# A change to a kernel

A Trainium2 kernel in Tile. Each change is traced through the code before it is run; then its result is given, and at the end why.

## The reference

~~~python
import jax, jax.numpy as jnp
from jax import lax
import numpy as np
D_MODEL = 1024
BATCH = 1
SEQ = 1024
DEPTH = 2
N_MIXERS = 2
N_ATTN_LAYERS = (DEPTH + 1) // 2
N_POOL_LAYERS = DEPTH // 2
GRID_W = 64
EPS = 1e-6
HEAD_DIM = 64
N_HEADS = D_MODEL // HEAD_DIM
N_KV_HEADS = 4
GQA_GROUP = N_HEADS // N_KV_HEADS
Q_BLOCK = 128
ROPE_THETA = 10000.0
ROPE_PAIRS = HEAD_DIM // 4
QKV_DIM = (N_HEADS + 2 * N_KV_HEADS) * HEAD_DIM
POOL_WINDOWS = (2, 4, 8, 16)
N_POOL_GROUPS = len(POOL_WINDOWS)
POOL_GROUP_W = D_MODEL // N_POOL_GROUPS
MEM_LEN = 256
X_HEADS = 4
X_HEAD_DIM = D_MODEL // X_HEADS
D_FF = 2816
CONV_W = 3
kernel_name = "hybrid_axial_gqa_pool_encoder"
def rmsnorm(x, gain):
    x32 = x.astype(jnp.float32)
    y = x32 * lax.rsqrt(jnp.mean(x32 * x32, axis=-1, keepdims=True) + EPS)
    return (y * gain.astype(jnp.float32)).astype(x.dtype)
def axial_rope_tables(seq_len):
    n_rows = seq_len // GRID_W
    row = jnp.repeat(jnp.arange(n_rows, dtype=jnp.float32), GRID_W)
    col = jnp.tile(jnp.arange(GRID_W, dtype=jnp.float32), n_rows)
    inv_freq = ROPE_THETA ** (-jnp.arange(ROPE_PAIRS, dtype=jnp.float32) / ROPE_PAIRS)
    ang = jnp.stack([row[:, None] * inv_freq, col[:, None] * inv_freq], axis=1)
    return jnp.cos(ang), jnp.sin(ang)
def apply_axial_rope(x, cos, sin):
    b, s, h, d = x.shape
    xs = x.astype(jnp.float32).reshape(b, s, h, 2, 2, ROPE_PAIRS)
    x1, x2 = xs[..., 0, :], xs[..., 1, :]
    c = cos[None, :, None]
    sn = sin[None, :, None]
    out = jnp.stack([x1 * c - x2 * sn, x2 * c + x1 * sn], axis=-2)
    return out.reshape(b, s, h, d).astype(x.dtype)
def axial_gqa_attention(h, w_qkv, q_gain, k_gain, w_o):
    b, s, _ = h.shape
    qkv = h @ w_qkv
    q_end = N_HEADS * HEAD_DIM
    k_end = q_end + N_KV_HEADS * HEAD_DIM
    q = qkv[..., :q_end].reshape(b, s, N_HEADS, HEAD_DIM)
    k = qkv[..., q_end:k_end].reshape(b, s, N_KV_HEADS, HEAD_DIM)
    v = qkv[..., k_end:].reshape(b, s, N_KV_HEADS, HEAD_DIM)
    q = rmsnorm(q, q_gain)
    k = rmsnorm(k, k_gain)
    cos, sin = axial_rope_tables(s)
    q = apply_axial_rope(q, cos, sin) * (HEAD_DIM ** -0.5)
    k = apply_axial_rope(k, cos, sin)
    n_blk = s // Q_BLOCK
    qb = q.reshape(b, n_blk, Q_BLOCK, N_KV_HEADS, GQA_GROUP, HEAD_DIM).transpose(1, 0, 3, 4, 2, 5)
    kt = k.transpose(0, 2, 1, 3)
    vt = v.transpose(0, 2, 1, 3)
    def attend_block(q_blk):
        scores = jnp.einsum('bkgqd,bksd->bkgqs', q_blk, kt).astype(jnp.float32)
        p = jax.nn.softmax(scores, axis=-1).astype(vt.dtype)
        return jnp.einsum('bkgqs,bksd->bkgqd', p, vt)
    o = lax.map(attend_block, qb)
    o = o.transpose(1, 0, 4, 2, 3, 5).reshape(b, s, N_HEADS * HEAD_DIM)
    return o @ w_o
def multiscale_pool_mixer(h, w_grp, scale):
    b, s, d = h.shape
    hg = h.astype(jnp.float32).reshape(b, s, N_POOL_GROUPS, POOL_GROUP_W)
    csum = jnp.concatenate(
        [jnp.zeros((b, 1, N_POOL_GROUPS, POOL_GROUP_W), jnp.float32), jnp.cumsum(hg, axis=1)], axis=1)
    t = jnp.arange(s)[:, None]
    win = jnp.array(POOL_WINDOWS, dtype=jnp.int32)[None, :]
    lo = jnp.clip(t - win // 2, 0, s)
    hi = jnp.clip(t + win - win // 2, 0, s)
    s_hi = jnp.take_along_axis(csum, hi[None, :, :, None], axis=1)
    s_lo = jnp.take_along_axis(csum, lo[None, :, :, None], axis=1)
    count = (hi - lo).astype(jnp.float32)[None, :, :, None]
    mixed = (s_hi - s_lo) / count - hg
    y = jnp.einsum('bsgc,gcd->bsgd', mixed, w_grp.astype(jnp.float32)).reshape(b, s, d)
    return (y * scale.astype(jnp.float32)).astype(h.dtype)
def memory_cross_attention(h, mem_n, w_q, w_kv, w_o):
    b, s, _ = h.shape
    m = mem_n.shape[1]
    q = (h @ w_q).reshape(b, s, X_HEADS, X_HEAD_DIM) * (X_HEAD_DIM ** -0.5)
    kv = mem_n @ w_kv
    k = kv[..., :D_MODEL].reshape(b, m, X_HEADS, X_HEAD_DIM)
    v = kv[..., D_MODEL:].reshape(b, m, X_HEADS, X_HEAD_DIM)
    scores = jnp.einsum('bshd,bmhd->bhsm', q, k).astype(jnp.float32)
    p = jax.nn.softmax(scores, axis=-1).astype(v.dtype)
    o = jnp.einsum('bhsm,bmhd->bshd', p, v).reshape(b, s, D_MODEL)
    return o @ w_o
def conv_gated_ffn(h, w_up, conv_w, conv_b, w_down):
    u = h @ w_up
    up = jnp.pad(u, ((0, 0), (1, 1), (0, 0)))
    u = up[:, :-2] * conv_w[0] + up[:, 1:-1] * conv_w[1] + up[:, 2:] * conv_w[2] + conv_b
    gate, val = u[..., :D_FF], u[..., D_FF:]
    return (jax.nn.silu(gate) * val) @ w_down
def setup_inputs(seed: int = 0) -> dict:
    key = jax.random.key(seed)
    ks = jax.random.split(key, 24)
    f32 = jnp.float32
    def nrm(k, shape, scale):
        return jax.random.normal(k, shape, f32) * scale
    def gain(k, shape):
        return 1.0 + 0.05 * jax.random.normal(k, shape, f32)
    na, nb = N_ATTN_LAYERS, N_POOL_LAYERS
    return {
        "x": nrm(ks[0], (BATCH, SEQ, D_MODEL), 1.0),
        "mem": nrm(ks[1], (BATCH, MEM_LEN, D_MODEL), 1.0),
        "attn_norm": gain(ks[2], (na, D_MODEL)),
        "attn_w_qkv": nrm(ks[3], (na, D_MODEL, QKV_DIM), D_MODEL ** -0.5),
        "attn_q_gain": gain(ks[4], (na, HEAD_DIM)),
        "attn_k_gain": gain(ks[5], (na, HEAD_DIM)),
        "attn_w_o": nrm(ks[6], (na, N_HEADS * HEAD_DIM, D_MODEL), (N_HEADS * HEAD_DIM) ** -0.5),
        "pool_norm": gain(ks[7], (nb, D_MODEL)),
        "pool_w": nrm(ks[8], (nb, N_POOL_GROUPS, POOL_GROUP_W, POOL_GROUP_W), POOL_GROUP_W ** -0.5),
        "pool_scale": gain(ks[9], (nb, D_MODEL)),
        "xattn_norm": gain(ks[10], (DEPTH, D_MODEL)),
        "mem_norm": gain(ks[11], (DEPTH, D_MODEL)),
        "xattn_w_q": nrm(ks[12], (DEPTH, D_MODEL, D_MODEL), D_MODEL ** -0.5),
        "xattn_w_kv": nrm(ks[13], (DEPTH, D_MODEL, 2 * D_MODEL), D_MODEL ** -0.5),
        "xattn_w_o": nrm(ks[14], (DEPTH, D_MODEL, D_MODEL), D_MODEL ** -0.5),
        "ffn_norm": gain(ks[15], (DEPTH, D_MODEL)),
        "ffn_w_up": nrm(ks[16], (DEPTH, D_MODEL, 2 * D_FF), D_MODEL ** -0.5),
        "ffn_conv_w": nrm(ks[17], (DEPTH, CONV_W, 2 * D_FF), CONV_W ** -0.5),
        "ffn_conv_b": nrm(ks[18], (DEPTH, 2 * D_FF), 0.02),
        "ffn_w_down": nrm(ks[19], (DEPTH, D_FF, D_MODEL), D_FF ** -0.5),
        "final_norm": gain(ks[20], (D_MODEL,)),
    }
def reference(x, mem, attn_norm, attn_w_qkv, attn_q_gain, attn_k_gain, attn_w_o,
              pool_norm, pool_w, pool_scale,
              xattn_norm, mem_norm, xattn_w_q, xattn_w_kv, xattn_w_o,
              ffn_norm, ffn_w_up, ffn_conv_w, ffn_conv_b, ffn_w_down,
              final_norm):
    ia = 0
    ib = 0
    for i in range(DEPTH):
        if i % N_MIXERS == 0:
            x = x + axial_gqa_attention(rmsnorm(x, attn_norm[ia]), attn_w_qkv[ia],
                                        attn_q_gain[ia], attn_k_gain[ia], attn_w_o[ia])
            ia += 1
        else:
            x = x + multiscale_pool_mixer(rmsnorm(x, pool_norm[ib]), pool_w[ib], pool_scale[ib])
            ib += 1
        x = x + memory_cross_attention(rmsnorm(x, xattn_norm[i]), rmsnorm(mem, mem_norm[i]),
                                       xattn_w_q[i], xattn_w_kv[i], xattn_w_o[i])
        x = x + conv_gated_ffn(rmsnorm(x, ffn_norm[i]), ffn_w_up[i], ffn_conv_w[i],
                               ffn_conv_b[i], ffn_w_down[i])
    return rmsnorm(x, final_norm)
_drawn_inputs = setup_inputs
def setup_inputs(seed=0):
    import zlib
    import numpy as np
    out = dict(_drawn_inputs(seed))
    spreads = {}
    factors = {'attn_norm': 8.0,
     'attn_q_gain': 8.0,
     'attn_k_gain': 8.0,
     'xattn_norm': 7.677,
     'mem_norm': 5.33,
     'ffn_conv_b': 9.59,
     'pool_norm': 3.791,
     'pool_scale': 3.934,
     'ffn_norm': 3.691}
    for name, (base, spread) in spreads.items():
        noise = np.random.default_rng([zlib.crc32(name.encode()), seed]).standard_normal(out[name].shape)
        drawn = base * np.exp(spread * noise) if base else spread * noise
        out[name] = __import__('jax').numpy.asarray(drawn.astype(out[name].dtype))
    for name, factor in factors.items():
        out[name] = (out[name] * factor).astype(out[name].dtype)
    return out
~~~

## The kernel

This version passes the check below. Parts that the changes do not touch are left out, as marked.

~~~python
from contextlib import ExitStack
from functools import partial
import numpy as np
import concourse.bass as bass
import concourse.tile as tile
from concourse import mybir
from concourse.masks import make_identity
F32 = mybir.dt.float32
F32R = mybir.dt.float32r
AF = mybir.ActivationFunctionType
OP = mybir.AluOpType
AX = mybir.AxisListType
P = 128
D = 1024
S = 1024
NT = S // P
NK = D // P
# ... lines 18 to 21 left out
NKV = 4
# ... lines 23 to 25 left out
MEM = 256
XH = 4
XHD = D // XH
FF = 2816
NF = FF // P
PAD = 8
PIECE = P - 2 * PAD
NPIECE = -(-S // PIECE)
LAST = S - (NPIECE - 1) * PIECE
# ... lines 35 to 38 left out
NQ = NF // 2 - 1
# ... lines 40 to 52 left out
    parts = []
    for w in WINDOWS:
        lo, hi = np.clip(t - w // 2, 0, S), np.clip(t + w - w // 2, 0, S)
        inside = (t[:, None] >= lo[None, :]) & (t[:, None] < hi[None, :])
        b = inside / (hi - lo)[None, :].astype(np.float64) - np.eye(S)
        first, last = np.zeros((P, PIECE)), np.zeros((P, LAST))
# ... lines 59 to 61 left out
    return np.ascontiguousarray(np.concatenate(parts, axis=1).astype(np.float32))
def skewed(n, *stages):
    for step in range(n + max(lag for lag, _ in stages)):
        for lag, stage in stages:
            if 0 <= step - lag < n:
                stage(step - lag)
class Slots:
    def __init__(self, tiles):
        self.tiles = tiles
        self.freed = {(i, h): 0 for i in range(len(tiles)) for h in range(2)}
        self.clock = 0
    def whole(self):
        return [i for i in range(len(self.tiles)) if (i, 0) in self.freed and (i, 1) in self.freed]
    def get(self):
        i = min(self.whole(), key=lambda i: max(self.freed[i, 0], self.freed[i, 1]))
        del self.freed[i, 0], self.freed[i, 1]
        return i
    def put(self, *slots):
        self.put_half(*((i, h) for i in slots for h in range(2)))
    def get_half(self):
# ... lines 82 to 87 stand in the diff
            self.freed[h] = self.clock
    def v(self, i, a):
        return self.tiles[i].rearrange("p (a b) -> p a b", a=a)
    def hv(self, h):
        return self.tiles[h[0]][:, h[1] * 1024:(h[1] + 1) * 1024]
# ... lines 93 to 99 stand in the diff
        self.room = {pool: [0.0] * n for pool, n in room.items()}
        self.ops, self.last, self.since, self.users, self.clock = [], {}, {}, {}, 0.0
        self.known, self.pools, self.ended = {}, {}, {}
    def add(self, kind, n, emit, reads=(), writes=(), take=(), uses=(), gives=None, late=None):
# ... lines 104 to 123 left out
    def hold(self, pool, key, ended=lambda: None):
        self.pools[key], self.ended[key] = pool, ended
# ... lines 126 to 136 left out
        uses = {k: len(ops) for k, ops in self.users.items()}
# ... lines 138 to 184 left out
class Seven:
    LO, HI = slice(0, 512), slice(512, 1024)
    def __init__(self, kn, w, columns, X, Xd, gain):
        self.kn, self.nc, self.R = kn, kn.nc, kn.R
        self.w, self.columns, self.X, self.Xd, self.gain = w, columns, X, Xd, gain
        self.H, self.raws, self.place, self.ops, self.bank, self.ps, self.r = {}, {}, {}, {}, {}, {}, {}
# ... lines 191 to 193 left out
    def norm(self, t):
        x = self.X[t]
        self.nc.vector.scalar_tensor_tensor(x, x, self.r.pop(t), self.gain, op0=OP.mult, op1=OP.mult)
    def turn(self, t):
        self.ps[t] = [self.kn.psB() for _ in range(2)]
        for b in range(NK):
            self.nc.tensor.transpose(self.ps[t][b // 4][:, b % 4 * P:(b % 4 + 1) * P],
                                     self.X[t][:, b * P:(b + 1) * P], self.kn.ident)
# ... lines 202 to 208 left out
        lo, hi = self.LO, self.HI
        src = {"T2": self.X[t][:, hi], "T3": self.X[t][:, lo], "T4": self.X[t - 1][:, hi]}[name]
# ... lines 211 to 214 left out
        nc, ps, lo, hi = self.nc, self.ps[t], self.LO, self.HI
# ... lines 216 to 222 left out
        nc, ps, lo, hi = self.nc, self.ps.pop(t), self.LO, self.HI
# ... lines 224 to 234 left out
        x, y, hi = self.X[t - 1], self.X[t], self.HI
        self.sub(e, x[:, hi], x[:, hi], y[:, hi])
    def load(self, f, j):
        c = self.columns(f)[j]
        src = self.w[:, c:c + P].rearrange("(k p) n -> p k n", p=P)
        self.nc.sync.dma_start(out=self.raws[f][j].rearrange("p (k n) -> p k n", k=NK), in_=src)
    def first_load(self, f, n):
        self.raws[f] = [self.kn.scr() for _ in range(n)]
        self.place[f] = [f"raw{f}{j}" for j in range(3)]
# ... lines 244 to 248 left out
    def block(self, f, name):
        j, h = self.AT[name]
        return self.raws[f][j][:, h * 512:(h + 1) * 512]
# ... lines 252 to 256 left out
    def high(self, f, name):
        h = self.ops[f, name] = self.R.get_half()
        self.kn.high(self.halves(h)[0], self.block(f, name))
    def low(self, f, name):
        self.kn.low(*self.halves(self.ops[f, name]), self.block(f, name))
# ... lines 262 to 265 left out
    PRODUCTS = {2: ("A12", "B21", "x", "g", 0), 1: ("A11", "B11", "z", "g", 0), 5: ("S1", "T1", "y", "v", 1),
# ... lines 267 to 269 left out
        R = self.R
        left, right, bank = self.PRODUCTS[n][:3]
# ... lines 272 to 281 left out
    def read(self, f, n, how):
        _, _, bank, name, h = self.PRODUCTS[n]
# ... lines 284 to 287 left out
        if how == "copy":
            self.nc.scalar.copy(out, p)
        else:
            self.nc.vector.tensor_tensor(out=out, in0=p, in1=out, op=OP.add)
# ... lines 292 to 303 stand in the diff
        for i, (n, t) in enumerate(steps):
            gemm(n, t)
            free(n, t)
# ... lines 307 to 319 left out
    def plan_rest(self, plan):
        X = lambda t, h: (f"X{t}", h)
        nc, lo, hi = self.nc, self.LO, self.HI
# ... lines 323 to 327 left out
        def sub(out, p, q, reads, writes, uses=(), late=None):
# ... lines 329 to 331 left out
        ps = lambda g: lambda: self.ps[t][g]
        at = lambda ap, h: lambda: ap[:, h]
        banks = [("turned", g) for g in range(2)]
# ... lines 335 to 351 left out
    def plan_load(self, plan, f, *js):
        for j in js:
            plan.add("load", 1, partial(self.load, f, j), (), [(self.place[f][j], h) for h in range(2)], uses=[self.place[f][j]])
# ... lines 355 to 367 left out
    def plan_product(self, plan, f, n, last):
        left, right, bank, name, h = self.PRODUCTS[n]
# ... lines 370 to 374 left out
        plan.add("product", 12, emit, [op] + [("H", right, t) for t in (1, 3, 5, 7)], [(bank, f)],
                 [("A" if bank == "x" else "B", (bank, f))] if fresh else (), [op] + ([] if fresh else [(bank, f)]),
                 ("half", 4) if last else None)
        u, new = (name, f), n in (2, 5)
        how = "add" if (u, h) in plan.last else "copy"
# ... lines 380 to 385 stand in the diff
        pool = lambda name, **k: ctx.enter_context(tc.tile_pool(name=name, bufs=1, **k))
        self.cst = pool("cst")
# ... lines 388 to 390 left out
        self.R = Slots([self.rp.tile([P, 2048], F32R, name=f"R{i}") for i in range(N_SLOTS)])
        nc = self.nc
        self.ident = self.cst.tile([P, P], F32, name="ident")
        make_identity(nc, self.ident)
        self.WT = {}
        self.mh = self.cst.tile([P, 8], F32, name="mh")
        nc.vector.memset(self.mh, -0.5)
    def psA(self):
        return self.ps.tile([P, 1024], F32, name="pA", bufs=self.banks[0])
    def psB(self):
        return self.ps.tile([P, 512], F32, name="pB", bufs=self.banks[1])
    def psum(self, name, *banks):
        self.banks = banks
        self.ps = self.tc.tile_pool(name=name, bufs=1, space=bass.MemoryType.PSUM, reuse_waits="tile")
        return self.ps
    def scr(self):
        return self.fp.tile([P, 1024], F32, name="scr", bufs=6)
    def stat(self, n, name):
        return self.st.tile([P, n], F32, name=name, bufs=4)
    def high(self, hi, src):
        self.nc.scalar.activation(hi, src, AF.Copy)
    def low(self, hi, lo, src):
        self.nc.vector.tensor_tensor(out=lo, in0=src, in1=hi.bitcast(F32), op=OP.subtract)
    def hi_lo(self, hi, lo, src, scale=None):
# ... lines 415 to 421 left out
    def load_w(self, hi, lo, src, a):
        rv = self.scr().rearrange("p (a b) -> p a b", a=a)
        self.nc.sync.dma_start(out=rv, in_=src)
        self.hi_lo(hi, lo, rv)
    def load_piece(self, w, c0, slots):
        src = w[:, c0:c0 + 256].rearrange("(k p) n -> p k n", p=P)
# ... lines 428 to 430 left out
    def stage_piece(self, w, c0, slots, gs=(0, 1)):
        src = w[:, c0:c0 + 256].rearrange("(k p) n -> p k n", p=P)
        h, l = (self.R_(s).rearrange("p (a b) -> p a b", a=8) for s in slots)
        parts = []
# ... lines 435 to 443 left out
        src = w[:, n * 512:(n + 1) * 512].rearrange("(k p) n -> p k n", p=P)
# ... lines 445 to 463 left out
    def row_rstd(self, x, junk=None):
        ss = self.stat(1, "ss")[:x.shape[0]]
        junk = self.psA() if junk is None else junk
        self.nc.scalar.activation(junk, x, AF.Square, accum_out=ss)
# ... lines 468 to 470 left out
        self.nc.vector.scalar_tensor_tensor(dst, x, r, gain, op0=OP.mult, op1=OP.mult)
# ... lines 472 to 478 left out
    def mm3(self, out, ah, al, bh, bl, start, stop, more=False):
# ... lines 480 to 483 left out
    def put_T(self, slots, t):
        def put(g, p):
            h, l = (self.R.v(s, 4)[:, :, (t % 4) * P:(t % 4 + 1) * P] for s in slots[2 * g:2 * g + 2])
            self.hi_lo(h, l, p)
        return put
# ... lines 489 to 516 stand in the diff
            hs[t] = self.scr()
            self.normed(X[t], gain, hs[t])
# ... lines 519 to 523 left out
    def attention(self):
        nc, R, a, tc = self.nc, self.R, self.a, self.tc
# ... lines 526 to 530 left out
        Q, prs, OT, sums = {}, {}, [], {}
        def scores(u):
            if u in prs:
# ... lines 534 to 540 stand in the diff
                for part in range(2):
                    nc.tensor.matmul(s[:, kh * 512:(kh + 1) * 512], q,
                                     R.v(K[part][kh], 4)[:, kv],
# ... lines 544 to 555 left out
        with tc.tile_pool(name="qk", bufs=1, reuse_waits="tile") as qk, self.psum("psq", 1, 6) as self.ps:
# ... lines 557 to 582 left out
            def lhs(t):
                return lambda k: self.blk(hT[t // 4], k, slice((t % 4) * P, (t % 4 + 1) * P))
# ... lines 585 to 637 left out
            def load(i):
                hs[i] = self.scr()
                nc.sync.dma_start(out=hs[i], in_=xin[i * P:(i + 1) * P, :])
# ... lines 641 to 724 left out
        self.ps = self.ctx.enter_context(self.psum("ps", 2, 4))
        with tc.tile_pool(name="at", bufs=1, reuse_waits="tile") as at:
# ... lines 727 to 733 left out
            def values(u):
# ... lines 735 to 751 left out
                if hh % 2:
                    hi, lo = (R.v(x, 8)[:, hh // 2] for x in OT[j])
# ... lines 754 to 758 left out
            skewed(len(units), (0, scores), (2, turn_p), (3, values))
            R.put(*V, *K[0], *K[1])
        return OT
# ... lines 762 to 802 stand in the diff
        self.load_piece(self.a["xattn_w_q"][i], c * 256, ws)
        return ws
    def cross_q(self, qT, c, half, ws, hT, ms=(0, 1)):
        R = self.R
        wh, wl = (R.v(s, 8) for s in ws)
        if not ms[0]:
            qT[c, half] = R.get()
        qv = R.tiles[qT[c, half]].rearrange("p (m i n) -> p m i n", m=2, i=2)
        for m in ms:
            p = self.psB()
            cols = slice(m * P, (m + 1) * P)
            for k in range(NK):
# ... lines 815 to 823 stand in the diff
            if c:
                ws = self.cross_piece(i, c)
            for half in range(2):
                if (c, half) not in qT:
                    self.cross_q(qT, c, half, ws, hT)
                    ahead()
# ... lines 830 to 851 stand in the diff
            p3 = pr.rearrange("p (h m) -> p h m", h=XH)
            rs = self.stat(4, "sum4")
            for h in range(XH):
                nc.scalar.activation(p3[:, h], s[:, h], AF.Exp, bias=nm[:, h:h + 1], accum_out=rs[:, h:h + 1])
            ri = self.stat(4, "inv4")
# ... lines 857 to 864 stand in the diff
            self.transposed(prs.pop(t), self.put_T(PT[t % 2], t // 2))
        def values(half, ms):
            pt = PT[half]
# ... lines 868 to 870 left out
            for m in ms:
                p = self.psB()
                cols = slice(m * P, (m + 1) * P)
# ... lines 874 to 883 left out
        for t in range(4):
            scores(2 * t + 1)
            turn(2 * t)
        values(0, (0, 1))
        turn(1)
# ... lines 889 to 904 stand in the diff
                return
# ... lines 906 to 918 stand in the diff
        c3 = cw[:2 * NF, :512].rearrange("p (j c) -> p j c", j=4)
        nc.sync.dma_start(out=c3[:, :3], in_=a["ffn_conv_w"][i].rearrange("j (f c) -> f j c", c=P))
        nc.sync.dma_start(out=c3[:, 3], in_=a["ffn_conv_b"][i].rearrange("(f c) -> f c", c=P))
        def turn():
            cp = self.psB()[:, :4 * 2 * NF].rearrange("p (j f) -> p j f", j=4)
            for j in range(4):
                nc.tensor.transpose(cp[:, j, :], c3[:, j, :], self.ident[:2 * NF, :2 * NF])
# ... lines 926 to 950 stand in the diff
        G = self.tc.dram_tile([2 * P, S], F32, name=f"G{i}")
        G7 = self.tc.dram_tile([NQ, P, 7 * 512], F32, name=f"Gs{i}")
        WT = self.WT.pop(i)
        C, fixed, half = {}, {}, U.half
        def taps(name, j):
            def centre(f):
# ... lines 957 to 1000 left out
        PLACE = ("A12", "A22", "S4", "S3", "A11", "S1", "S2")
# ... lines 1002 to 1008 left out
            def add(out, p, q, op, reads, writes, uses=()):
                plan.add("add", 512, lambda: nc.vector.tensor_tensor(out=out(), in0=p(), in1=q(), op=op), reads, writes,
                         uses=uses, late=late)
# ... lines 1012 to 1019 left out
        GA = {}
# ... lines 1021 to 1023 left out
            def fetch():
                GA[raw] = self.scr()
                nc.sync.dma_start(out=GA[raw][:, :w].rearrange("p (q c) -> p q c", c=256),
                                  in_=G7[qs[0]:qs[-1] + 1, :, at:at + 256].rearrange("q p c -> p q c"))
            def high():
                hs = GA[r, g, n] = [R.get_half(), R.get_half()]
                self.high(R.hv(hs[0])[:, :w], GA[raw][:, :w])
            def low():
                h, l = (R.hv(h)[:, :w] for h in GA[r, g, n])
                self.low(h, l, GA.pop(raw)[:, :w])
# ... lines 1034 to 1037 left out
        WD, raws = {}, {}
# ... lines 1039 to 1048 left out
            def high(n, j, h):
                x = WD[q, n] = R.get_half()
                self.high(U.halves(x)[0], raws[q, j][:, h * 512:(h + 1) * 512])
            def low(n, j, h):
                self.low(*U.halves(WD[q, n]), raws[q, j][:, h * 512:(h + 1) * 512])
# ... lines 1054 to 1061 left out
        banks = {}
# ... lines 1063 to 1085 left out
                def back(t=t):
                    X[t] = home[t]
                    nc.sync.dma_start(out=X[t], in_=Xd[t * P:(t + 1) * P, :])
# ... lines 1089 to 1099 left out
        hl, raw = {}, {}
        def plan_operand(plan, kind, f, late):
            o, parts = ("raw", kind, f), [("part", kind, f, j) for j in range(2)]
            def fetch():
                raw[kind, f] = self.scr()
                src = G[(f - 2 * NQ) * P:(f + 1 - 2 * NQ) * P, :] if kind == "g" else wd[f * P:(f + 1) * P, :]
                nc.sync.dma_start(out=raw[kind, f], in_=src)
            def high():
                hs = hl[kind, f] = [R.get_half(), R.get_half()]
                self.high(R.hv(hs[0]), raw[kind, f])
            def low():
                self.low(*(R.hv(h) for h in hl[kind, f]), raw.pop((kind, f)))
            plan.add("load", 1, fetch, [("G", f)] if kind == "g" else (), [o], [("scr", o)])
            plan.add("copy", 1024, high, [o], parts, [("half", None)] * 2, [o])
            plan.add("add", 1024, low, [o, *parts], parts, uses=[o], late=late)
        def main():
# ... lines 1116 to 1154 stand in the diff
                if n == 4:
                    plan_conv(plan, "v", f)
                    plan_gated(plan, f, {0: 4.0, 1: 8.0, 2: 12.0, NF - 2: 8.0, NF - 1: 4.0}.get(f, 14.0))
# ... lines 1158 to 1178 left out
        nc, R, a = self.nc, self.R, self.a
# ... lines 1180 to 1183 left out
        gain = self.st.tile([P, NK], F32, name="pgain")
# ... lines 1185 to 1199 left out
    def pool_mixer(self, X, wp, band, before, done, ready):
        nc, R, a = self.nc, self.R, self.a
        wh, wl = (R.v(s, 8) for s in wp)
        band = band[:, :4 * (2 * PIECE + LAST)].rearrange("p (w c) -> p w c", w=4)
        norm, hT = self.norm_into(X, self.bcast(a["xattn_norm"][1]))
        Y, mT = {}, {}
# ... lines 1206 to 1244 left out
        ws, parts = [], {}
        def load(g):
            if not g:
                ws.extend((R.get(), R.get()))
            parts[g], = self.stage_piece(a["xattn_w_q"][1], 0, ws, (g,))
        qT = {}
# ... lines 1251 to 1261 left out
        with self.tc.manual_schedule():
            for step in range(NT + 8):
                for lag, stage in POOL_ORDER:
                    t = step - lag
                    if stage in ("fetch", "scale", "mix"):
                        last = NT - 1 if stage == "fetch" else NT
                        js = range(last, NPIECE) if t == last else range(t, t + 1) if t < last else []
                    else:
                        js = [t]
# ... lines 1271 to 1273 left out
        R.put(*wp)
        return hT
# ... lines 1276 to 1298 stand in the diff
                if t >= NT - 2:
                    R.put(*O[t % 2])
# ... lines 1301 to 1307 stand in the diff
                gain = self.bcast(a["final_norm"])
                def last(t):
                    h = self.scr()
# ... lines 1311 to 1337 left out
~~~

## The check

Each version is built for the chip and then run in the instruction-level simulator with its race detector on. The run must end, and the outputs must be finite and agree with the reference within bounds. A version can fail by a data race, a semaphore race, a deadlock, NaN or inf, wrong values, a read of memory that it has not written, or a refusal by the build. The simulator fills memory that was never written with NaN and refuses most reads of bytes that still belong to an earlier tile. Tile gives a tile its slot at its first write; tiles of one tag take their slots in the order in which the code first writes them, while other ready work may be reordered; a deadlock over slots is found when the kernel is built.

## Change 1, to the kernel above

~~~diff
--- before.py
+++ after.py
@@ -82,6 +82,15 @@
         h = min(self.freed, key=lambda h: (self.freed[h], (h[0], 1 - h[1]) in self.freed))
         del self.freed[h]
         return h
+    def get_halves(self, n):
+        hs = []
+        for _ in range(n):
+            if self.whole():
+                i = self.get()
+                hs += [(i, 0), (i, 1)]
+            else:
+                hs += [self.get_half(), self.get_half()]
+        return hs
     def put_half(self, *hs):
         self.clock += 1
         for h in hs:
@@ -93,7 +102,7 @@
 class Plan:
     KINDS = {"product": ("PE", 0.0, 0.2267, 0.20), "turn": ("PE", 0.0, 0.109, 0.20), "add": ("DVE", 0.067, 0.00104, 0.12),
              "tap": ("DVE", 0.127, 0.00104, 0.12), "copy": ("ACT", 0.07, 0.00087, 0.135),
-             "centre": ("ACT", 0.26, 0.00087, 0.13), "load": ("SP", 0.0, 0.40, 3.80)}
+             "centre": ("ACT", 0.26, 0.00087, 0.13), "square": ("ACT", 0.09, 0.00104, 1.2), "load": ("SP", 0.0, 0.40, 3.80)}
     AHEAD = 30.0
     def __init__(self, free, room):
         self.free = {"PE": 0.0, "DVE": 0.0, "ACT": 0.0, "SP": 0.0, **free}
@@ -292,12 +301,12 @@
     @staticmethod
     def half(u, h):
         return u.rearrange("p (t h c) -> p h t c", h=2, c=P)[:, h]
-    def begin(self, gemm, add, free, between):
+    def begin(self, gemm, add, free, between, ahead):
         late, split = self.late, self.split
         steps = ((0, 0), (0, 2), (1, 0), (1, 2), (0, 4), (1, 4), (0, 6), (1, 6),
                  (0, 1), (1, 1), (0, 3), (1, 3), (0, 5), (0, 7), (1, 5), (1, 7))
         turns = {3: 0, 4: 2, 6: 4, 8: 6, 10: 1, 12: 3, 15: 5}
-        extras = {1: between, 11: lambda: self.first_load(0, 3), 12: lambda: self.first_load(1, 1),
+        extras = {0: ahead, 4: ahead, 5: between, 6: ahead, 8: ahead, 11: lambda: self.first_load(0, 3), 12: lambda: self.first_load(1, 1),
                   13: lambda: [self.sum(0, n) for n in ("S1", "S2", "S3")],
                   14: lambda: (split(0, "A12", "A11"), late("T2", 1), late("T2", 3)),
                   15: lambda: late("T3", 1)}
@@ -380,6 +389,38 @@
         plan.add(how, 512, partial(self.read, f, n, how),
                  [(bank, f)] + ([(u, h)] if how == "add" else []), [(u, h)], [("scr", u)] if new else (),
                  [(bank, f)] + ([] if new else [u]))
+    REST = ("S2", "sum S4", "S4", "S3", "A22")
+    EVERY = ("A12", "A11", "sum S1", "S1", "sum S2", "sum S3", *REST)
+    def plan_first(self, plan, n, places):
+        for f, js in ((0, (0, 1, 2)), (1, (0,))):
+            for j in js:
+                plan.hold("scr", self.place[f][j])
+        for name in ("A12", "A11"):
+            plan.hold("half", ("op", 0, name))
+        self.raws[1].extend(self.X[t] for t in places[1])
+        self.place[1][1:] = [f"X{t}" for t in places[1]]
+        for f in range(2, n):
+            self.raws[f], self.place[f] = ([what(t) for t in places[f % 2 * 2]] for what in (self.X.__getitem__, "X{}".format))
+        self.plan_left(plan, 0, "S1", *self.REST)
+    @staticmethod
+    def order(n):
+        order = [(2, 0), (1, 0), None, (2, 1), (1, 1), (5, 0), (5, 1), (3, 0), (3, 1), (6, 0), (6, 1), (7, 0), (7, 1),
+                 (4, 0), (2, 2), (4, 1)]
+        for f in range(2, n):
+            order += [(1, f), (5, f), (6, f), (3, f), (7, f)] + ([(2, f + 1)] if f + 1 < n else []) + [(4, f)]
+        return order
+    def plan_step(self, plan, item, count):
+        if item is None:
+            self.plan_rest(plan)
+            self.plan_load(plan, 1, 1)
+            self.plan_left(plan, 1, *self.EVERY)
+            return None, None
+        n, f = item
+        if n == 2 and f > 1:
+            self.plan_load(plan, f, 0, 1)
+            self.plan_left(plan, f, *self.EVERY)
+        self.plan_product(plan, f, n, f == count - 1)
+        return item
 class Kernel:
     def __init__(self, ctx, tc, a, out):
         self.ctx, self.tc, self.nc, self.a, self.out = ctx, tc, tc.nc, a, out
@@ -489,28 +530,6 @@
     def blk(self, slots, k, cols):
         h, l = slots[2 * (k // 4):2 * (k // 4) + 2]
         return self.R.v(h, 4)[:, k % 4, cols], self.R.v(l, 4)[:, k % 4, cols]
-    def project(self, w, lhs, X, norm, free, ahead):
-        ws = None
-        go = []
-        for n in range(2):
-            ws = self.load_rows(w, n)
-            def gemm(t):
-                p = self.psB()
-                for k in range(NK):
-                    self.mm3(p, *lhs(t, k), *self.blk(ws, k, slice(0, 512)), k == 0, k == NK - 1)
-                x = X[t][:, n * 512:(n + 1) * 512]
-                self.nc.vector.tensor_tensor(out=x, in0=p, in1=x, op=OP.add)
-                if n:
-                    norm[0](t)
-                    free(t)
-                    if t == NT - 3:
-                        go.append(ahead())
-            def turn(t):
-                if t == NT - 1:
-                    go[0]()
-                norm[1](t)
-            skewed(NT, (0, gemm), *([(1, turn)] if n else []))
-            self.R.put(*ws)
     def norm_into(self, X, gain):
         hT, hs = [], {}
         def first(t):
@@ -534,7 +553,7 @@
                 return
             j, hh, i = units[u]
             kv = hh // 4
-            c0 = (j % 2) * 256 + i * P
+            c0 = (j % 2 + 2 * i) * P
             q = R.v(Q[kv, j // 2], 4)[:, hh % 4, c0:c0 + P]
             s = self.psA()
             for kh in range(2):
@@ -762,41 +781,48 @@
     def memory_T(self, i):
         nc, R = self.nc, self.R
         gain = self.bcast(self.a["mem_norm"][i])
-        mT = [R.get(), R.get()]
+        mT = R.get_halves(2)
         for t in range(MEM // P):
             h = self.scr()
             nc.sync.dma_start(out=h, in_=self.a["mem"][0][t * P:(t + 1) * P, :])
             self.normed(h, gain, h)
             def put(g, p, t=t):
-                hi, lo = (R.v(s, 8)[:, 4 * g:4 * g + 4, t * P:(t + 1) * P] for s in mT)
-                self.hi_lo(hi, lo, p)
+                self.hi_lo(*self.memory_part(mT, g, t), p)
             self.transposed(h, put)
         return mT
-    def memory(self, i, mT):
+    def memory_part(self, mT, g, t):
+        return (self.R.hv(h).rearrange("p (k n) -> p k n", k=4)[:, :, t * P:(t + 1) * P] for h in mT[2 * g:2 * g + 2])
+    def quarter(self, hs, k, cols=slice(0, 256)):
+        return (self.R.hv(h).rearrange("p (k n) -> p k n", k=4)[:, k % 4, cols] for h in hs[k // 4 * 2:k // 4 * 2 + 2])
+    def memory(self, i, mT, first=None):
         nc, R = self.nc, self.R
         w = self.a["xattn_w_kv"][i]
         kT, v = [R.get(), R.get()], [R.get(), R.get()]
-        mh, ml = (R.v(s, 8) for s in mT)
         def part(c):
-            ws = [R.get(), R.get()]
-            self.load_piece(w, c * 256, ws)
-            wh, wl = (R.v(s, 8) for s in ws)
+            if first and not c:
+                ws = first
+            else:
+                ws = R.get_halves(2)
+                src = w[:, c * 256:(c + 1) * 256].rearrange("(k p) n -> p k n", p=P)
+                for g in range(2):
+                    h, l = (R.hv(x).rearrange("p (k n) -> p k n", k=4) for x in ws[2 * g:2 * g + 2])
+                    self.load_w(h, l, src[:, 4 * g:4 * g + 4, :], 4)
             for m in range(2):
                 p = self.psB()[:, :256]
                 cols = slice(m * P, (m + 1) * P)
                 for k in range(NK):
                     if c < 4:
-                        self.mm3(p, wh[:, k, cols], wl[:, k, cols], mh[:, k], ml[:, k], k == 0, k == NK - 1)
+                        self.mm3(p, *self.quarter(ws, k, cols), *self.quarter(mT, k), k == 0, k == NK - 1)
                     else:
-                        self.mm3(p, mh[:, k, cols], ml[:, k, cols], wh[:, k], wl[:, k], k == 0, k == NK - 1)
+                        self.mm3(p, *self.quarter(mT, k, cols), *self.quarter(ws, k), k == 0, k == NK - 1)
                 if c < 4:
                     self.hi_lo(R.v(kT[0], 8)[:, 2 * c + m], R.v(kT[1], 8)[:, 2 * c + m], p)
                 else:
                     cc = slice((c - 4) * 256, (c - 3) * 256)
                     self.hi_lo(R.v(v[0], 2)[:, m, cc], R.v(v[1], 2)[:, m, cc], p)
-            R.put(*ws)
+            R.put_half(*ws)
             if c == 7:
-                R.put(*mT)
+                R.put_half(*mT)
         return kT, v, part
     def cross_piece(self, i, c):
         ws = [self.R.get(), self.R.get()]
@@ -815,9 +841,102 @@
                 bh, bl = self.blk(hT[half], k, slice(0, 512))
                 self.mm3(p, wh[:, k, cols], wl[:, k, cols], bh, bl, k == 0, k == NK - 1)
             self.hi_lo(qv[:, m, 0], qv[:, m, 1], p, XHD ** -0.5)
-    def cross(self, i, hT, qT, ws):
-        nc, R = self.nc, self.R
-        ahead = self.down_sums(i)
+    def queries(self, i, lhs, X, free, ws):
+        nc, R, a = self.nc, self.R, self.a
+        Xd = self.tc.dram_tile([S, D], F32, name=f"Xq{i}")
+        U = Seven(self, a["xattn_w_q"][i], lambda f: (2 * f * P, (2 * f + 1) * P), X, Xd, self.bcast(a["xattn_norm"][i]))
+        steps = self.rows_by(lhs, X, free, ws)
+        ahead, plan_sums = self.down_sums(i)
+        q, nf, mem = {}, D // (2 * P), {}
+        def plan_split(plan, name, f, late):
+            u, c = (name, f), 2 * f + (name == "v")
+            parts = [("q", c, j) for j in range(2)]
+            def high():
+                hs = q[c] = [R.get_half(), R.get_half()]
+                nc.scalar.activation(R.hv(hs[0]), U.bank[f][name], AF.Copy, scale=XHD ** -0.5)
+            def low():
+                h, l = (R.hv(x) for x in q[c])
+                nc.vector.scalar_tensor_tensor(l, U.bank[f].pop(name), XHD ** -0.5, h.bitcast(F32), op0=OP.mult, op1=OP.subtract)
+            ins = [(u, 0), (u, 1)]
+            plan.add("copy", 1024, high, ins, parts, [("half", None)] * 2, [u], late=late)
+            plan.add("tap", 1024, low, [*ins, *parts], parts, uses=[u], late=late)
+        def plan_memory(plan):
+            def gain():
+                mem["gain"] = self.bcast(a["mem_norm"][i])
+            plan.add("load", 1, gain, (), ["mgain"], [("scr", "mgain")])
+            for t in range(MEM // P):
+                h, banks = f"mem{t}", [("mturned", t, g) for g in range(2)]
+                def fetch(t=t):
+                    mem[t] = self.scr()
+                    nc.sync.dma_start(out=mem[t], in_=a["mem"][0][t * P:(t + 1) * P, :])
+                def square(t=t):
+                    mem["r", t] = self.row_rstd(mem[t])
+                def norm(t=t):
+                    nc.vector.scalar_tensor_tensor(mem[t], mem[t], mem["r", t], mem["gain"], op0=OP.mult, op1=OP.mult)
+                def turn(t=t):
+                    mem["ps", t] = [self.psB() for _ in range(2)]
+                    for b in range(NK):
+                        nc.tensor.transpose(mem["ps", t][b // 4][:, b % 4 * P:(b % 4 + 1) * P],
+                                            mem[t][:, b * P:(b + 1) * P], self.ident)
+                def part(g, j, t=t):
+                    if "T" not in mem:
+                        mem["T"] = R.get_halves(2)
+                    hi, lo = self.memory_part(mem["T"], g, t)
+                    src = mem["ps", t][g].rearrange("p (a b) -> p a b", a=4)
+                    self.low(hi, lo, src) if j else self.high(hi, src)
+                plan.add("load", 1, fetch, (), [h], [("scr", h)])
+                plan.add("square", 1024, square, [h], [("r", h)], [("A", ("junk", t))], [h, ("junk", t)])
+                plan.add("tap", 1024, norm, [h, ("r", h), "mgain"], [h], uses=[h, "mgain"])
+                plan.add("turn", 8, turn, [h], banks, [("B", k) for k in banks], [h])
+                for g in range(2):
+                    k = ("mT", t, g)
+                    plan.add("copy", 512, partial(part, g, 0), [banks[g]], [k], () if t + g else [("half", None)] * 4, banks[g:g + 1],
+                             late=1.5)
+                    plan.add("add", 512, partial(part, g, 1), [banks[g], k], [k], uses=banks[g:g + 1], late=2.0)
+            for g in range(2):
+                raw, parts = ("kraw", g), [("kw", g, j) for j in range(2)]
+                def fetch(g=g):
+                    mem["raw", g] = self.scr()
+                    nc.sync.dma_start(out=mem["raw", g].rearrange("p (k n) -> p k n", k=4),
+                                      in_=a["xattn_w_kv"][i][:, :256].rearrange("(k p) n -> p k n", p=P)[:, 4 * g:4 * g + 4])
+                def high(g=g):
+                    hs = mem["w", g] = [R.get_half(), R.get_half()]
+                    self.high(R.hv(hs[0]), mem["raw", g])
+                def low(g=g):
+                    self.low(*(R.hv(h) for h in mem["w", g]), mem["raw", g])
+                plan.add("load", 1, fetch, (), [raw], [("scr", raw)])
+                plan.add("copy", 1024, high, [raw], parts, [("half", None)] * 2, [raw], late=3.0)
+                plan.add("add", 1024, low, [raw, *parts], parts, uses=[raw], late=3.0)
+        def main():
+            U.begin(*steps, lambda: None, lambda: None)
+            U.H["T4"] = [R.get(), R.get()]
+            plan = Plan({"DVE": 6.5, "ACT": 4.9}, {"scr": 2, "A": 2, "B": 4, "half": len(R.freed)})
+            U.plan_first(plan, nf, {1: (1, 3), 0: (5, 7, 0), 2: (1, 3, 2)})
+            done = set()
+            for item in U.order(nf):
+                if item == (7, nf - 1):
+                    plan_memory(plan)
+                n, f = U.plan_step(plan, item, nf)
+                if item is None:
+                    for k in range(4):
+                        plan_sums(plan, 20.0 + 13.0 * k, (("X4", "X6"), (X[4], X[6])))
+                done.add(item)
+                if n in (3, 6) and {(3, f), (6, f)} <= done:
+                    plan_split(plan, "g", f, 8.0)
+                if n == 4:
+                    plan_split(plan, "v", f, 8.0 if f < nf - 1 else 3.0)
+            for t in range(NT):
+                def back(t=t):
+                    nc.sync.dma_start(out=X[t], in_=Xd[t * P:(t + 1) * P, :])
+                plan.add("load", 1, back, (), [(f"X{t}", j) for j in range(2)], late=4.0)
+            plan.run()
+        with self.tc.manual_schedule():
+            main()
+        return (lambda c, t: (R.hv(h)[:, t * P:(t + 1) * P] for h in q[c])), (
+            lambda t: t == NT - 1 and R.put_half(*(h for hs in q.values() for h in hs))), mem["T"], ahead, mem["w", 0] + mem["w", 1]
+    def cross_queries(self, i, hT, qT, ws):
+        R = self.R
+        ahead, _ = self.down_sums(i)
         for c in range(XH):
             if c == 1:
                 mT = self.memory_T(i)
@@ -830,22 +949,23 @@
                 if c == XH - 1:
                     R.put(*hT[half])
             R.put(*ws)
-        kT, v, memory_part = self.memory(i, mT)
+        def block(c, t):
+            qv = R.tiles[qT[c // 2, t // 4]].rearrange("p (m i n) -> p m i n", m=2, i=2)
+            return (qv[:, c % 2, j, (t % 4) * P:(t % 4 + 1) * P] for j in range(2))
+        return block, lambda t: t % 4 == 3 and R.put(*(qT[h, t // 4] for h in range(XH))), mT, ahead
+    def cross(self, i, q, free, mT, ahead, first=None):
+        nc, R = self.nc, self.R
+        kT, v, memory_part = self.memory(i, mT, first)
         for c in range(4):
             memory_part(c)
-            ahead()
         kh, kl = (R.v(s, 8) for s in kT)
         vh, vl = (R.v(s, 2) for s in v)
         prs, PT, O = {}, {}, []
         def scores(t):
-            half = t // 4
-            tc_ = slice((t % 4) * P, (t % 4 + 1) * P)
             s = self.psA().rearrange("p (h m) -> p h m", h=XH)
             for h in range(XH):
-                qv = R.tiles[qT[h, half]].rearrange("p (m i n) -> p m i n", m=2, i=2)
                 for k in range(2):
-                    self.mm3(s[:, h], qv[:, k, 0, tc_], qv[:, k, 1, tc_], kh[:, 2 * h + k], kl[:, 2 * h + k],
-                             k == 0, k == 1)
+                    self.mm3(s[:, h], *q(2 * h + k, t), kh[:, 2 * h + k], kl[:, 2 * h + k], k == 0, k == 1)
             nm = self.stat(4, "nm4")
             nc.vector.tensor_reduce(nm, s, axis=AX.X, op=OP.max, negate=True)
             pr = prs[t] = self.scr()
@@ -857,8 +977,7 @@
             nc.vector.reciprocal(ri, rs)
             for h in range(XH):
                 nc.gpsimd.tensor_scalar(p3[:, h], p3[:, h], ri[:, h:h + 1], 1.0, op0=OP.mult, op1=OP.mult)
-            if t % 4 == 3:
-                R.put(*(qT[h, half] for h in range(XH)))
+            free(t)
         def turn(t):
             if t < 2:
                 PT[t] = [R.get() for _ in range(4)]
@@ -889,16 +1008,30 @@
         values(0, (2, 3))
         turn(3)
         turn(5)
+        ahead()
         values(0, (4, 5))
         turn(7)
+        ahead()
         values(0, (6, 7))
+        ahead()
+        R.put(*kT)
+        ws = self.load_rows(self.a["xattn_w_o"][i], 0)
         values(1, range(NK))
-        R.put(*kT, *v)
-        return O
+        R.put(*v)
+        return O, ws, ahead
     def down_sums(self, i):
         nc, wd = self.nc, self.a["ffn_w_down"][i]
         WT = self.WT[i] = [self.tc.dram_tile([4, P, 512], F32, name=f"Wt{i}_{q}") for q in range(NQ)]
         raws, todo = {}, iter(range(NQ + 1))
+        def load(q, j):
+            nc.sync.dma_start(out=raws[q][j], in_=wd[(2 * q + j) * P:(2 * q + j + 1) * P, :])
+        def at(q, b):
+            return raws[q][b // 2][:, b % 2 * 512:(b % 2 + 1) * 512]
+        def subtract(q, out, x, y):
+            nc.vector.tensor_tensor(out=at(q, out), in0=at(q, x), in1=at(q, y), op=OP.subtract)
+        def store(q, n, b):
+            nc.sync.dma_start(out=WT[q][n], in_=at(q, b))
+        STEPS = ((0, 0, 1, 0), (2, 1, 3, 1), (1, 3, 3, 0), (3, 2, 2, 3))
         def ahead():
             q = next(todo, None)
             if q is None:
@@ -906,13 +1039,41 @@
             if q < NQ:
                 raws[q] = [self.scr() for _ in range(2)]
                 for j in range(2):
-                    nc.sync.dma_start(out=raws[q][j], in_=wd[(2 * q + j) * P:(2 * q + j + 1) * P, :])
-            if q:
-                (b11, b12), (b21, b22) = ((r[:, :512], r[:, 512:]) for r in raws.pop(q - 1))
-                for n, out, x, y in ((0, b11, b12, b11), (2, b12, b22, b12), (1, b22, b22, b11), (3, b21, b21, b22)):
-                    nc.vector.tensor_tensor(out=out, in0=x, in1=y, op=OP.subtract)
-                    nc.sync.dma_start(out=WT[q - 1][n], in_=out)
-        return ahead
+                    load(q, j)
+            if q - 1 in raws:
+                for n, out, x, y in STEPS:
+                    subtract(q - 1, out, x, y)
+                    store(q - 1, n, out)
+                del raws[q - 1]
+        def planned(plan, late, tiles=None):
+            q = next(todo)
+            raw = tiles[0] if tiles else [("wsum", q, j) for j in range(2)]
+            spot = [(raw[b // 2], b % 2) for b in range(4)]
+            def first():
+                raws[q] = tiles[1] if tiles else [self.scr() for _ in range(2)]
+                for j in range(2):
+                    load(q, j)
+            plan.add("load", 2, first, (), spot, () if tiles else [("scr", k) for k in raw], raw, late=late)
+            for n, out, x, y in STEPS:
+                plan.add("add", 512, partial(subtract, q, out, x, y), [spot[x], spot[y]], [spot[out]], uses=raw, late=late + 5.0)
+                plan.add("load", 1, partial(store, q, n, out), [spot[out]], uses=raw, late=late + 7.0)
+        return ahead, planned
+    def rows_by(self, lhs, X, free, ws):
+        nc, R = self.nc, self.R
+        def gemm(n, t):
+            ps[t] = self.psB()
+            for k in range(NK):
+                self.mm3(ps[t], *lhs(t, k), *self.blk(ws[n], k, slice(0, 512)), k == 0, k == NK - 1)
+        def add(n, t):
+            x = X[t][:, n * 512:(n + 1) * 512]
+            nc.vector.tensor_tensor(out=x, in0=ps.pop(t), in1=x, op=OP.add)
+        def freed(n, t):
+            if t == NT - 1:
+                R.put(*ws[n])
+            if n:
+                free(t)
+        ps = {}
+        return gemm, add, freed
     def conv_table(self, i):
         nc, a = self.nc, self.a
         cw = self.scr()
@@ -926,25 +1087,11 @@
             self.cv = self.cst.tile([P, 4, 2 * NF], F32, name="conv")
             nc.vector.tensor_copy(self.cv, cp)
         return turn
-    def ffn(self, i, w, lhs, X, free, late):
+    def ffn(self, i, w, lhs, X, free, late, ws, ahead):
         nc, R, a = self.nc, self.R, self.a
         Xd = self.tc.dram_tile([S, D], F32, name=f"Xd{i}")
         U = Seven(self, a["ffn_w_up"][i], lambda f: (f * P, (NF + f) * P), X, Xd, self.bcast(a["ffn_norm"][i]))
-        def gemm(n, t):
-            ps[t] = self.psB()
-            for k in range(NK):
-                self.mm3(ps[t], *lhs(t, k), *self.blk(ws[n], k, slice(0, 512)), k == 0, k == NK - 1)
-        def add(n, t):
-            x = X[t][:, n * 512:(n + 1) * 512]
-            nc.vector.tensor_tensor(out=x, in0=ps.pop(t), in1=x, op=OP.add)
-        def freed(n, t):
-            if t == NT - 1:
-                R.put(*ws[n])
-            if n:
-                free(t)
-        ps = {}
-        ws = [self.load_rows(w, n) for n in range(2)]
-        return self.ffn_main(i, U, X, Xd, late, partial(U.begin, gemm, add, freed, self.conv_table(i)))
+        return self.ffn_main(i, U, X, Xd, late, partial(U.begin, *self.rows_by(lhs, X, free, [ws, self.load_rows(w, 1)]), self.conv_table(i), ahead))
     def ffn_main(self, i, U, X, Xd, late, begin):
         nc, R = self.nc, self.R
         wd = self.a["ffn_w_down"][i]
@@ -1116,39 +1263,15 @@
             begin()
             U.H["T4"] = [R.get(), R.get()]
             plan = Plan({"DVE": 6.5, "ACT": 4.9}, {"scr": 2, "A": 2, "B": 4, "half": len(R.freed)})
-            for f, js in ((0, (0, 1, 2)), (1, (0,))):
-                for j in js:
-                    plan.hold("scr", U.place[f][j])
-            for name in ("A12", "A11"):
-                plan.hold("half", ("op", 0, name))
             places = {1: (1, 3), 0: (5, 7, 0), 2: (1, 3, 2)}
             fixed.update({0: X[4], 1: X[6]})
-            U.raws[1].extend(X[t] for t in places[1])
-            U.place[1][1:] = [f"X{t}" for t in places[1]]
-            for f in range(2, NF):
-                U.raws[f], U.place[f] = ([what(t) for t in places[f % 2 * 2]] for what in (X.__getitem__, "X{}".format))
-            order = [(2, 0), (1, 0), None, (2, 1), (1, 1), (5, 0), (5, 1), (3, 0), (3, 1), (6, 0), (6, 1), (7, 0), (7, 1),
-                     (4, 0), (2, 2), (4, 1)]
-            for f in range(2, NF):
-                order += [(1, f), (5, f), (6, f), (3, f), (7, f)] + ([(2, f + 1)] if f + 1 < NF else []) + [(4, f)]
-            rest = ("S2", "sum S4", "S4", "S3", "A22")
-            every = ("A12", "A11", "sum S1", "S1", "sum S2", "sum S3", *rest)
-            U.plan_left(plan, 0, "S1", *rest)
+            U.plan_first(plan, NF, places)
             done = set()
             phase = plan_phase(plan, places[0] + places[2] + (4, 6))
-            for item in order:
+            for item in U.order(NF):
                 if item == (4, NF - 1):
                     next(phase)
-                if item is None:
-                    U.plan_rest(plan)
-                    U.plan_load(plan, 1, 1)
-                    U.plan_left(plan, 1, *every)
-                    continue
-                n, f = item
-                if n == 2 and f > 1:
-                    U.plan_load(plan, f, 0, 1)
-                    U.plan_left(plan, f, *every)
-                U.plan_product(plan, f, n, f == NF - 1)
+                n, f = U.plan_step(plan, item, NF)
                 done.add(item)
                 if n in (3, 6) and {(3, f), (6, f)} <= done:
                     plan_conv(plan, "g", f)
@@ -1276,23 +1399,21 @@
     def run(self):
         nc, R, a = self.nc, self.R, self.a
         OT = self.attention()
+        ws = [self.load_rows(a["attn_w_o"][0], 0)]
         xp = self.ctx.enter_context(self.tc.tile_pool(name="xres", bufs=1, reuse_waits="tile"))
         X = [xp.tile([P, D], F32, name=f"X{t}") for t in range(NT)]
         for t in range(NT):
+            if t == NT - 2:
+                ws.append(self.load_rows(a["attn_w_o"][0], 1))
             nc.sync.dma_start(out=X[t], in_=a["x"][0][t * P:(t + 1) * P, :])
         def lhs(t, k):
-            return (R.v(s, 8)[:, k, (t % 2) * P:(t % 2 + 1) * P] for s in OT[t // 2])
+            return (R.v(s, 8)[:, k, t % 4 // 2 * P:(t % 4 // 2 + 1) * P] for s in OT[t // 4 * 2 + t % 2])
         def free(t):
-            if t % 2:
-                R.put(*OT[t // 2])
+            if t % 4 >= 2:
+                R.put(*OT[t // 4 * 2 + t % 2])
         ready = {}
-        def cross_ahead(i, hT):
-            ready["q"] = {}, self.cross_piece(i, 0)
-            return lambda: self.cross_q(ready["q"][0], 0, 0, ready["q"][1], hT)
-        norm, hT = self.norm_into(X, self.bcast(a["xattn_norm"][0]))
-        self.project(a["attn_w_o"][0], lhs, X, norm, free, lambda: cross_ahead(0, hT))
         for i in range(2):
-            O = self.cross(i, hT, *ready["q"])
+            O, ws, ahead = self.cross(i, *(self.cross_queries(i, hT, *ready["q"]) if i else self.queries(i, lhs, X, free, ws)))
             def lhs(t, k):
                 return self.blk(O[t % 2], k, slice(t // 2 * P, (t // 2 + 1) * P))
             def free(t):
@@ -1301,7 +1422,7 @@
             def late():
                 if i == 0:
                     ready["pool"] = self.pool_weights()
-            rest, done = self.ffn(i, a["xattn_w_o"][i], lhs, X, free, late)
+            rest, done = self.ffn(i, a["xattn_w_o"][i], lhs, X, free, late, ws, ahead)
             if i == 0:
                 hT = self.pool_mixer(X, *ready["pool"], rest, done, ready)
             else:
~~~

### Trace

1. Hunks in order.
   - `get_halves(n)`: returns 2n half slots, taking whole slots where one is free.
   - `KINDS` gains `"square"`, a planner cost on ACT.
   - `begin` gains `ahead`, called at steps 0, 4, 6 and 8.
   - `plan_first`, `order`, `plan_step`: the FFN planning code moved into `Seven`.
   - `project` removed.
   - `c0` in the attention scores changes: a different query tile per (j, i).
   - `memory_T` and `memory`: operands held in halves and read by `quarter`.
   - `queries` is new: layer 0 output projection, X spilled to `Xq0`, Q by seven products, memory preparation, first four weight sums in `X[4]`, `X[6]`.
   - `cross_queries` and `cross`: the old Q path is split off, `ahead()` moves to three places, and `load_rows` of `xattn_w_o` comes before `values(1)`.
   - `down_sums`: `ahead` rewritten, `planned` added, shared dict `raws` and iterator `todo`.
   - `rows_by`, `ffn`, `ffn_main`, `run`: shared gemm steps, and `lhs`/`free` follow the new tile order.

2. Does the new query order agree with its reader? Scores take tile `4*(j//2) + j%2 + 2*i`. For j=0 that is tiles 0 and 2; for j=3, tiles 5 and 7. `lhs(t)` reads `OT[t//4*2 + t%2]`, block `t%4//2`: t=2 gives OT[0] block 1, t=5 gives OT[3] block 0, t=7 gives OT[3] block 1. These agree. Whether any early scores are issued before tile 2 is ready is in lines left out.

3. Is OT freed too early? In `steps`, (1,0) comes before (1,2), and `free(2)` puts OT[0] then. (1,4) before (1,6), (1,1) before (1,3), and (1,5) before (1,7) do the same for OT[2], OT[1] and OT[3]. All n=0 reads of each pair come earlier. `ws[0]` is put at (0,7), the last n=0 item, and `ws[1]` at (1,7). Closed by the printed `steps`.

4. Is Q indexed correctly? `columns(f) = (2fP, (2f+1)P)`, so "g" is block 2f and "v" is block 2f+1, which matches `c = 2*f + (name == "v")`. `scores` asks for `q(2*h + k, t)`, covering blocks 0 to 7 and four heads of 256. `half` separates even and odd tiles out of a natural token order, so `t*P:(t+1)*P` is tile t. The scale is in both parts: high is the rounded `bank*scale`, and low is `bank*scale - high`. On the second path, `qT[c//2, t//4]` with `m = c%2` gives the same block as before.

5. Memory halves. `memory_part(mT, g, t)` writes `mT[2g:2g+2]` viewed as 4 by 256, with t selecting 128 columns. `quarter(hs, k)` reads `hs[k//4*2 : k//4*2+2]` at `k%4`. For k=0, 3 and 7 that is pair 0 row 0, pair 0 row 3 and pair 1 row 3. `mem["w",0] + mem["w",1]` is [h, l, h, l], the same layout. The return of `queries` has five members in the order `cross` takes them. The "square" operation puts its junk in `psA`, claimed as ("A", ("junk", t)).

6. Slots. Old layer 0 at c=3, half=0 held 7 qT, 8 hT, 2 mT and 2 ws, so N_SLOTS is at least 19. Before `values(1)` the new code holds v 2, PT[1] 4, O[0] 4 and ws 4, and O[1] brings that to 18. The count fits. Q now takes 16 halves through `get_half`, so `R.get()` needs enough slots still whole. The halves' positions depend on the plan's order, whose scheduler lines are left out, so this stays open.

7. Count the weight sums in layer 0. NF = 22, NQ = 10, and `todo` is `range(11)`. `plan_sums` runs for k = 0..3 and takes q = 0, 1, 2, 3. `cross` calls `ahead()` three times: q = 4, 5, 6. `begin` calls it four times: q = 7, 8, 9, 10. All sums are reached.

8. What does the dict hold at the hand-over from `planned` to `ahead`? In `planned`, `first` executes `raws[q] = tiles[1] if tiles else ...` with `tiles[1] = (X[4], X[6])`. The following adds and stores are `partial(subtract, q, ...)` and `partial(store, q, ...)`, and none removes an entry. The only removal is `del raws[q - 1]` inside `ahead`. After `plan.run()` the dict therefore has keys 0, 1, 2 and 3, all naming X[4] and X[6].

9. Is X[4] safe inside the plan itself? The sums use keys ("X4", h) and ("X6", h), and are added after `plan_rest`. Each new load names the same spots as writes. At the end `back` loads `X[t]` from `Xd` with writes `(f"X{t}", j)`. The planner's hazard lines are left out, but the keys match. After the plan, X[4] and X[6] are meant to hold the residual stream again.

10. First `ahead()` in `cross`, i = 0: `q = next(todo)` gives 4. `raws[4]` gets two `scr` tiles and two loads. Then comes `if q - 1 in raws`. q - 1 is 3, and key 3 is present by step 8, so the body runs with q - 1 = 3:
    - (0, 0, 1, 0): `X[4][:, :512] = X[4][:, 512:] - X[4][:, :512]`, stored to `WT[3][0]`.
    - (2, 1, 3, 1): `X[4][:, 512:] = X[6][:, 512:] - X[4][:, 512:]`, stored to `WT[3][2]`.
    - (1, 3, 3, 0): `X[6][:, 512:] = X[6][:, 512:] - X[4][:, :512]`, stored to `WT[3][1]`.
    - (3, 2, 2, 3): `X[6][:, :512] = X[6][:, :512] - X[6][:, 512:]`, stored to `WT[3][3]`.

    This happens after `queries` has emitted its `back` loads, so the operands are residual rows of tiles 4 and 6 and not rows of `ffn_w_down`.

11. Could anything undo it? Keys 0, 1 and 2 are never looked up again, since the next q is 5 and its q - 1 = 4 is a genuine pending entry in scratch. Nothing reloads X[4] or X[6] from `Xq0`. `rows_by` in the FFN then does `x = p + x` on the damaged tiles, and `begin` goes on to norm and store them as the new residual. Tile's tracking orders `back`, the subtraction, the store and the later add, so this is no race; it is a well ordered wrong computation. `WT[3]`, which held correct sums from the plan, is overwritten too, so the down projection reads differences of activations as weights for that group.

12. Layer 1 uses `cross_queries`, which discards `planned` (`ahead, _`). There every key comes from `ahead`: at q=0, -1 is absent, and each later q finds the one before. Seven, three and four calls exceed 11, and the `q is None` branch returns. That path is sound.

13. Size of the error: rows 512 to 639 and 768 to 895 of the residual are replaced by differences of residual halves, and one of ten groups of down sums is replaced for all tokens. Everything stays finite, since only subtractions of finite, written values are involved. The final rmsnorm does not hide it.

14. Weighing. The stale `raws[3]` is certain on every schedule, as it follows from Python control flow at build time. The fragmentation in step 6 is only possible, and would show as a build failure. No unordered access or unwritten read was found. The expected outcome is a run that ends with finite outputs far from the reference, caused by `if q - 1 in raws` meeting the entry `planned` left behind.

Verdict before the run: it gives wrong values (chance of passing: 4 in 100).

### Result

The version gave wrong values.

~~~text
output 0 (1, 1024, 1024): relative error 1.410e+00 (under 2e-2 is asked for); farthest at (0, 322, 834): -5.905028343200684 for 2.5789413452148438
~~~

## Trying a fix

Step 10 found the fault: `if q - 1 in raws` accepts the planned key 3. Weight-sized sums replaced by residual differences in `WT[3]` reach every token, hence 1.410e+00 and a farthest row, 322, outside tiles 4 and 6. The repair must let `ahead` finish only groups it loaded itself.

~~~diff
--- before.py
+++ after.py
@@ -1023,5 +1023,5 @@
         nc, wd = self.nc, self.a["ffn_w_down"][i]
         WT = self.WT[i] = [self.tc.dram_tile([4, P, 512], F32, name=f"Wt{i}_{q}") for q in range(NQ)]
-        raws, todo = {}, iter(range(NQ + 1))
+        raws, todo, pending = {}, iter(range(NQ + 1)), set()
         def load(q, j):
             nc.sync.dma_start(out=raws[q][j], in_=wd[(2 * q + j) * P:(2 * q + j + 1) * P, :])
@@ -1039,7 +1039,8 @@
             if q < NQ:
                 raws[q] = [self.scr() for _ in range(2)]
+                pending.add(q)
                 for j in range(2):
                     load(q, j)
-            if q - 1 in raws:
+            if q - 1 in pending:
                 for n, out, x, y in STEPS:
                     subtract(q - 1, out, x, y)
~~~

In layer 0 the call with q = 4 now only loads, and q = 5 to 10 finish groups 4 to 9; groups 0 to 3 stay as planned. Layer 1 still finishes all ten. No tile, slot or load is added, and one group's work disappears. What remains is a second numeric fault hidden by an error this large, perhaps in the new query or memory planning; the printed indexing gives no sign of one. Chance of passing: 90 in 100.

The patched version passed the check.

The pass confirms that the entries left by `planned` were the fault, and that no second fault in the new query or memory planning exceeds the bounds; the patched version was not run on a chip. The patch cures it: `pending` holds only groups that `ahead` loaded. It adds no ordering and gives up no part of the change. Keys 0 to 3 stay in `raws` unused, and the printed code shows no other place to mend.

## Why change 1 failed

A key in a shared dictionary shows that its buffers were named once, not that work on them is still owed. This follows from the code's own control flow at build time: the emitted arithmetic is wrong, so a chip would be harmed too. Before the change only `ahead` filled `raws`, and `raws.pop(q - 1)` removed each group as it was finished.

The trace in hindsight. The verdict before the run was right. Steps 8 and 10 decided it, and both hold. The recount agrees: 4 planned sums and 3 + 4 calls of `ahead` cover `range(11)`, and the four `STEPS` write all four halves. Step 12's seven calls in `cross_queries` rest on left-out pool lines that fill `qT`; the printed loop bounds them at eight. Step 6 left open whether enough whole slots remain; the patched version, with the same slot allocation, shows that the build accepts it. The pass gives no sign against steps 2 to 5.

To carry over. When a change lets a second producer fill a dictionary that an older function tests for pending work, check that entries already finished cannot pass that test, above all when they name tiles since reloaded with other data.
